# A change to a kernel

A Trainium2 kernel in raw Bass. Each change is traced through the code before it is run; then its result is given, and at the end why.

## The inputs

From the reference program:

~~~python
D_MODEL = 1024
BATCH = 1
SEQ = 512
DEPTH = 2
N_META = 16
HG_HEADS = 8
HG_KDIM = 128
HG_VDIM = 128
HG_WIDTH = HG_HEADS * HG_VDIM
HG_QK_WIDTH = HG_HEADS * HG_KDIM
CHUNK = 16
AT_HEADS = 8
AT_HEAD_DIM = 64
AT_WIDTH = AT_HEADS * 2 * AT_HEAD_DIM
MIX_WIDTH = HG_WIDTH + AT_WIDTH
Q_BLOCK = 128
ROPE_THETA = 10000.0
NORM_EPS = 1e-6
F_FLOOR = 1e-30
IN_COLS = (HG_QK_WIDTH, HG_QK_WIDTH, HG_QK_WIDTH, HG_WIDTH, HG_WIDTH,
           AT_WIDTH, AT_WIDTH, AT_WIDTH, AT_WIDTH)
IN_WIDTH = 9216
kernel_name = "hymba_hgrn2_diffattn_encoder"
_drawn_inputs = setup_inputs
def setup_inputs(seed: int = 0) -> dict:
    key = jax.random.key(seed)
    ks = jax.random.split(key, 10)
    f32 = jnp.float32
    return {
        "x": jax.random.normal(ks[0], (BATCH, SEQ, D_MODEL), f32),
        "meta_tokens": jax.random.normal(ks[1], (N_META, D_MODEL), f32),
        "norm_g": 1.0 + 0.02 * jax.random.normal(ks[2], (DEPTH, D_MODEL), f32),
        "w_in": jax.random.normal(ks[3], (DEPTH, D_MODEL, IN_WIDTH), f32) * D_MODEL ** -0.5,
        "hg_lb_logits": jax.random.normal(ks[4], (DEPTH, 2, HG_QK_WIDTH), f32),
        "hg_norm_g": 1.0 + 0.02 * jax.random.normal(ks[5], (DEPTH, HG_VDIM), f32),
        "diff_lambda": 0.1 * jax.random.normal(ks[6], (DEPTH, 4, AT_HEAD_DIM), f32),
        "diff_subln_g": 1.0 + 0.02 * jax.random.normal(ks[7], (DEPTH, 2 * AT_HEAD_DIM), f32),
        "w_out": jax.random.normal(ks[8], (DEPTH, MIX_WIDTH, D_MODEL), f32) * MIX_WIDTH ** -0.5,
        "final_norm_g": 1.0 + 0.02 * jax.random.normal(ks[9], (D_MODEL,), f32),
    }
def setup_inputs(seed=0):
    import zlib
    import numpy as np
    out = dict(_drawn_inputs(seed))
    spreads = {}
    factors = {'hg_norm_g': 4.737, 'diff_subln_g': 6.23, 'final_norm_g': 2.855}
    for name, (base, spread) in spreads.items():
        noise = np.random.default_rng([zlib.crc32(name.encode()), seed]).standard_normal(out[name].shape)
        drawn = base * np.exp(spread * noise) if base else spread * noise
        out[name] = jnp.asarray(drawn.astype(out[name].dtype))
    for name, factor in factors.items():
        out[name] = (out[name] * factor).astype(out[name].dtype)
    return out
~~~

## The kernel

This version passes the check below. Parts that the changes do not touch are left out, as marked.

~~~python
import math
from contextlib import ExitStack
import concourse.bass as bass
import numpy as np
from concourse import mybir
P = 128
DEPTH = 2
D_MODEL = 1024
N_META = 16
SEQ = 512
T = N_META + SEQ
HALF = T // 2
HG_HEADS = 8
AT_HEADS = 8
AT_HEAD_DIM = 64
HEADS = HG_HEADS + AT_HEADS
KT = D_MODEL // P
IN_TILES = 9216 // P
OUT_TILES = D_MODEL // P
NORM_EPS = 1e-6
# ... lines 21 to 26 stand in the diff
AT_TILES = ("aq", "ak", "av", "ag")
LAST = DEPTH - 1
SCALED = ("zf", "zb", "q", "v", "g", "av", "ag")
REAL_ONLY = ("q", "g", "aq", "ag", "outA", "outB", "outC")
STAGE_USE = {"zf": 0, "zb": 1, "g": 2, "aq": 0, "ak": 1, "ag": 2}
TOTALS_AT = {}
_at = 0
for _m in (2, 4, 8, 16, 32, 64, 128):
    TOTALS_AT[_m] = _at
    _at += T // _m
TOTALS = _at
EARLY_TILES = 4
EARLY_K = KT - 1
def layer_units():
    units = []
    for c in range(HEADS):
        units += [(what, c, i, c - 1) for i, what in enumerate(HG_TILES if c < HG_HEADS else AT_TILES)]
        if c == HG_HEADS + 1:
            units += [("outA", c, j, c - 1) for j in range(OUT_TILES)]
    units += [("outB", HEADS, j, HEADS - 1) for j in range(EARLY_TILES)]
    units += [("outB", HEADS, j, HEADS) for j in range(EARLY_TILES, EARLY_TILES + 2)]
    units += [("outC", HEADS, 0, HEADS)]
    return units + [("outB", HEADS, j, HEADS) for j in range(EARLY_TILES + 2, OUT_TILES)]
UNITS = layer_units()
LAYER_UNITS = len(UNITS)
FIRST_UNIT = {c: next(i for i, u in enumerate(UNITS) if u[1] == c and u[0] != "outA") for c in range(HEADS)}
OUT_A_END = max(i for i, u in enumerate(UNITS) if u[0] == "outA") + 1
OUT_B = UNITS.index(("outB", HEADS, 0, HEADS - 1))
OUT_LATE = OUT_B + EARLY_TILES
OUT_C = OUT_LATE + 2
TILE_ORDER = (EARLY_TILES, EARLY_TILES + 1, *range(EARLY_TILES), *range(EARLY_TILES + 2, OUT_TILES))
CUT_AFTER = {OUT_C: range(EARLY_TILES + 2), OUT_C + 1: (EARLY_TILES + 2,), OUT_C + 2: (EARLY_TILES + 3,)}
THIRD_UNIT = 2
WARM_UP = 18
TURN_KEYS = LEVELS + 1
HG_STEPS = LEVELS + 5
KF, KB, QB, QF = range(4)
TURNS = LEVELS - 1
PRODUCTS = LEVELS - 2
NEAR_STEP = 5
COPIES = LEVELS - 2
READY = LEVELS + 1
AT_STEPS = 2 * 6 + 1
HG_FEED = (2, 4, 5, 3, 3, 3, 3, 3, 3, 3, 3, 3, 2)
SHORT_FEED = (2, 4, 5, 3, 3, 3, 3, 3, 3, 2, 3, 3, 2)
AT_FEED = (3, 3, 3, 2, 2, 3, 2, 3, 2, 3, 2, 2, 2)
LAST_FEED = (3, 3, 3, 3, 2, 2, 2, 2, 2, 2, 2, 1, 1)
STACK_AFTER = {FIRST_UNIT[c] + (12 if c == HG_HEADS + 1 else 6): c - HG_HEADS for c in range(HG_HEADS, HEADS)}
def steps_of(c):
    return HG_STEPS if c < HG_HEADS else AT_STEPS
def mix_step(c):
    return HG_STEPS - 2 if c < HG_HEADS else 2 if c == HG_HEADS else 3
def stack_steps(l, c):
    last = 2 * query_chunks(l) - 1
    return (TURN_KEYS, TURN_KEYS + 1) if c < HG_HEADS else (last, last + 1)
def low_steps(l, c):
    last = 2 * query_chunks(l) - 1
    return (TURN_KEYS + 1, TURN_KEYS + 2) if c < HG_HEADS else (last + 1, last + 1)
def share_fed(c, s):
    if c < HG_HEADS:
        shares = SHORT_FEED if len(fed_pieces(c)) == sum(SHORT_FEED) else HG_FEED
    else:
        shares = AT_FEED if c < HEADS - 1 else LAST_FEED
    return sum(shares[:s + 1]) / sum(shares)
def fed_units(c):
    fed = [i for i, u in enumerate(UNITS) if u[3] == c]
    return fed[0], fed[-1] + 1
def pieces_per_unit(c):
    return EARLY_K if c == HEADS - 1 else KT
def carried(c):
    return min(c + 1, 3) if c < HG_HEADS - 1 else 0
def own_pieces(c):
    first, end = fed_units(c)
    pieces = [(i, k) for i in range(first, end) for k in range(pieces_per_unit(c))]
    if c == HEADS - 1:
        late = EARLY_K - 1
        two_units = [p for p in pieces if p[0] < first + 2]
        pieces = [p for p in two_units if p[1] < late] + [p for p in two_units if p[1] == late] + \
            pieces[len(two_units):]
    return pieces
# ... lines 107 to 114 left out
def units_after(c, s):
    earlier, now = pieces_by(c, s - 2), pieces_by(c, s - 1)
    last = {i: at for at, (i, k) in enumerate(fed_pieces(c)) if k == pieces_per_unit(c) - 1}
    return [i for i, at in last.items() if earlier <= at < now]
# ... lines 119 to 128 left out
def gated_by(l, what, c):
    at = l * (3 * HG_HEADS + AT_HEADS)
    if what == "ag":
        return at + 3 * HG_HEADS + c - HG_HEADS + 1
    return at + 3 * c + STAGE_USE[what] + 1
# ... lines 134 to 143 left out
def raised():
    steps, taken = {}, set()
    for i, at in sorted(LANDED.items()):
        while at in taken:
            at += 1
        steps[i] = at
        taken.add(at)
# ... lines 151 to 169 left out
def encoder_trunk(nc, x_t, w_units, norm_g, lb_logits, hg_gain, lambdas, at_gain, final_g,
# ... lines 171 to 180 left out
    with ctx:
        def sb(name, shape, dt=f32):
            return ctx.enter_context(nc.sbuf_tensor(name, shape, dt))
        def sem(name):
            return ctx.enter_context(nc.semaphore(name))
# ... lines 186 to 193 left out
        masks = sb("masks", [P, LEVELS - 1, P], i32)
        ident = sb("ident", [P, P])
        ones = sb("ones", [P, P])
# ... lines 197 to 215 left out
        k_level = qk_dec[:, 0, :, :]
        parity = sb("parity", [P, 2, P], f32r)
        q_level = sb("q_level", [P, 2, T])
# ... lines 219 to 248 left out
        pair = ctx.enter_context(nc.psum_tensor("pair", [P, 2, 512], f32))
        far = ctx.enter_context(nc.psum_tensor("far", [P, 2, 512], f32))
        main, meta = far[:, 0, :], far[:, 1, :]
# ... lines 252 to 344 left out
        halves = (slice(0, HALF), slice(HALF, T))
        comps = (slice(0, AT_HEAD_DIM), slice(AT_HEAD_DIM, P))
        both = slice(0, HALF)
        def chunk(c):
            return slice(N_META + c * P, N_META + (c + 1) * P)
        def evac_count(t):
            return t // 2 + 1
        def result(t):
            return pair if t % LAYER_UNITS == THIRD_UNIT else proj[t % 2]
        def last_out(l, j):
            own = proj[(l * LAYER_UNITS + OUT_C) % 2]
            if l == LAST:
                return (pair, own)[j % 2][:, j // 2:j // 2 + 1, :]
            return (pair, own, far, pair)[j][:, :, :]
        def squares(j):
            return slice((j % N_CHUNKS) * P, (j % N_CHUNKS + 1) * P)
        def two(ap):
            return ap.rearrange("p (h n) -> p h n", h=2)
        def block_half(x, m, half):
            first = 0 if m < N_META else N_META
            return x[:, :, first:T].rearrange("p a (b h m) -> p a b h m", h=2, m=m)[:, :, :, half, :]
        def block_totals(a, m, half):
# ... lines 367 to 370 left out
            return src.rearrange("p a (b h) -> p a b h", h=2)[:, :, :, half]
# ... lines 372 to 375 left out
        def tokens(l, what):
            return slice(N_META if short(l, what) else 0, T)
        def normed(n):
            return slice(N_META if n == DEPTH else 0, T)
# ... lines 380 to 386 left out
        def turned_out(j, half):
            other = 1 - last_unit % 2
            return ((pair[:, 0, :], pair[:, 1, :]), (main[:, :], proj[other][:, 1, :]),
                    (proj[other][:, 0, :], proj[1 - other][:, 0, :]), (pair[:, 0, :], pair[:, 1, :]))[j][half]
        def token_half(b):
            return slice(b * SEQ // 2, (b + 1) * SEQ // 2)
        def h_half(b):
            return slice(N_META + b * SEQ // 2, N_META + (b + 1) * SEQ // 2)
        def halves_of(c, first, m, cols_at, n):
            at = ops[:, c % 2, first, cols_at:cols_at + n]
            return bass.AP(tensor=at.tensor, offset=at.offset,
                           ap=[[8 * T, P], [2 * m, n // (2 * m)], [T + m, 2], [1, m]])
        def moved_halves(c, first, m):
            at = 0 if m < N_META else N_META
            whole = halves_of(c, first, m, at, T - at)
            part, blocks, half, one = whole.ap
            return bass.AP(tensor=whole.tensor, offset=whole.offset, ap=[part, half, blocks, one])
        def own_dots():
            at = dots[:, 0, :]
            return bass.AP(tensor=at.tensor, offset=at.offset, ap=[at.ap[0], [2, T // 2], [T + 1, 2]])
        def next_dots():
            at = dots[:, 0, :]
            return bass.AP(tensor=at.tensor, offset=at.offset + 1, ap=[at.ap[0], [2, T // 2], [T - 1, 2]])
        def products_done(g, lv):
            return g * PRODUCTS + lv - 1
        def facing_totals(m, first):
            at = gate_f[:, :, 0:T] if m == 1 else totals[:, :, TOTALS_AT[m]:TOTALS]
            skip = 1 if m == N_META else 0
            n_pairs = (T if m < N_META else SEQ) // (2 * m)
            across = at.ap[1][0]
            start, stride = (skip + 1, across - 1) if first == KF else (across + skip + 1, -across - 1)
            return bass.AP(tensor=at.tensor, offset=at.offset + start,
                           ap=[at.ap[0], [stride, 2], [2, n_pairs], [0, m]])
        block = ctx.enter_context(nc.Block())
        @block.sync
        def _(sp):
# ... lines 423 to 459 left out
        def _(pool):
            pool.memset(ones[:, :], 1.0).then_inc(ones_set, 1)
# ... lines 462 to 493 left out
        def _(act):
# ... lines 495 to 539 left out
            def root_rows(j):
# ... lines 541 to 543 left out
                act.activation(rows_rms[:, j:j + 1], meta[:, j:j + 1], ACT.Sqrt,
# ... lines 545 to 555 left out
            def evacuate(l, i):
                what, c, j, _ = UNITS[i]
# ... lines 558 to 566 left out
            def gate(l, i):
                what, c, _, _ = UNITS[i]
# ... lines 569 to 590 left out
            def copy_v(n):
                act.wait_ge(v_turned, n + 1)
                step(act.activation(v_main[:, :, :], main[:, :].rearrange("p (c n) -> p c n", c=4), ACT.Copy))
                act.activation(v_meta[0:N_META, :], meta[0:N_META, 0:P], ACT.Copy).then_inc(v_ready, 1)
# ... lines 595 to 605 left out
            def copy_first_level(g):
# ... lines 607 to 609 left out
                act.activation(score[:, :, :], pair[:, 0, :].rearrange("p (c n) -> p c n", c=N_CHUNKS),
# ... lines 611 to 614 left out
            def copy_keys(g, c, lv):
# ... lines 616 to 620 left out
                dst = k_level[:, lv % 2, first:T].rearrange("p (b h m) -> p b h m", h=2, m=m)
                act.activation(dst, halves_of(c, KF, m, first, T - first), ACT.Copy).then_inc(k_copied, 1)
            def copy_queries(g, c, lv):
# ... lines 624 to 628 left out
                dst = q_level[:, lv % 2, first:T].rearrange("p (b h m) -> p b h m", h=2, m=m)
                act.activation(dst, halves_of(c, QB, m, first, T - first), ACT.Copy).then_inc(q_copied, 1)
            def hgrn(l, c, s):
# ... lines 632 to 641 left out
                if s == TURN_KEYS:
                    copy_v(n)
                    act.wait_ge(k_turned, 2 * g + 1)
                    act.activation(cols[:, 0:4, :], pair[:, 0, :].rearrange("p (c n) -> p c n", c=4),
                                   ACT.Copy).then_inc(k_ready, 1)
                if s == TURN_KEYS + 1:
                    act.wait_ge(k_turned, 2 * g + 2)
                    step(act.activation(cols[:, 4:7, :],
                                        pair[:, 1, 0:3 * P].rearrange("p (c n) -> p c n", c=3), ACT.Copy))
                    act.activation(cols[0:N_META, 7, :], meta[0:N_META, 0:P], ACT.Copy)\
                        .then_inc(k_ready, 1)
                if s == HG_STEPS - 1:
# ... lines 654 to 657 left out
                    ins = act.activation(o_rows[:, 0:N_CHUNKS, :],
                                         main[:, :].rearrange("p (c n) -> p c n", c=4), ACT.Copy)
                    if chunks > N_CHUNKS:
                        step(ins)
                        ins = act.activation(o_rows[0:N_META, N_CHUNKS, :], meta[0:N_META, 0:P], ACT.Copy)
# ... lines 663 to 672 left out
            def copy_turned(a, j, chunks_before):
                rows = P if j < 4 else N_META
                act.wait_ge(p_turned, chunks_before + j + 1)
                step(act.activation(cols[:, 0:4, 0:rows],
                                    main[:, :].rearrange("p (c n) -> p c n", c=4)[:, :, 0:rows],
                                    ACT.Copy))
                act.activation(cols[0:N_META, 4, 0:rows], meta[0:N_META, 0:rows], ACT.Copy)\
                    .then_inc(pt_ready, 1)
            def attend(l, c, s):
# ... lines 682 to 686 left out
                if i < chunks:
# ... lines 688 to 691 left out
                    act.activation(two(decay[0:rows, 2 * (i % 2) + comp, :]), pair[0:rows, :, both],
# ... lines 693 to 696 left out
                if comp == 0 and 2 <= i < 2 + chunks:
# ... lines 698 to 704 left out
                    act.activation(o_rows[0:rows, j, :], meta[0:rows, 0:P], ACT.Copy, scale=inv)\
# ... lines 706 to 745 left out
            for l in range(DEPTH):
# ... lines 747 to 755 left out
                if l == 0:
                    step(act.activation(parity[:, 0, :].rearrange("p (n h) -> p n h", h=2)[:, :, 0], ones[:, 0:P // 2], ACT.Copy))
                    act.activation(parity[:, 1, :].rearrange("p (n h) -> p n h", h=2)[:, :, 1], ones[:, 0:P // 2], ACT.Copy)\
# ... lines 759 to 779 left out
                for i in range(OUT_LATE, LAYER_UNITS):
                    if i < OUT_C:
                        raise_next(l * LAYER_UNITS + i)
                    for _ in range(EARLY_TILES if i == OUT_C else 1):
# ... lines 784 to 805 left out
        def _(dve):
# ... lines 807 to 887 left out
            def evacuate(l, i):
                what, c, _, _ = UNITS[i]
# ... lines 890 to 927 left out
            def base_rows():
                dve.wait_ge(squares_summed, 1)
                dve.tensor_scalar(rows_base[:, :], main[:, 0:N_CHUNKS], D_MODEL * NORM_EPS, None, ALU.add)\
# ... lines 931 to 939 left out
            def follow(l, i):
                what, c, j, _ = UNITS[i]
# ... lines 942 to 988 left out
            def finish_turn(l, i):
                what, c, _, _ = UNITS[i]
# ... lines 991 to 1006 left out
            def copy_level(g, lv):
                dve.wait_ge(level_done, products_done(g, lv))
                src = pair[:, lv % 2, :].rearrange("p (c n) -> p c n", c=N_CHUNKS)
# ... lines 1010 to 1016 left out
            def copy_near(g):
# ... lines 1018 to 1020 left out
                dve.copy_predicated(score[:, :, :], mask, main[:, :].rearrange("p (c n) -> p c n", c=N_CHUNKS))\
                    .then_inc(near_read, 1)
            def copy_meta_levels(g):
                dve.wait_ge(level_done, products_done(g, META_LEVELS - 1))
                w = step(dve.tensor_copy(score_meta[0:N_META, 0:N_META], meta[0:N_META, N_META:2 * N_META]))
                for lv in range(2, META_LEVELS):
                    after(w)
                    ins = dve.copy_predicated(score_meta[0:N_META, 0:N_META], masks[0:N_META, lv - 1, 0:N_META],
                                              meta[0:N_META, lv * N_META:(lv + 1) * N_META])
# ... lines 1030 to 1033 left out
            def total_pairs(lv):
# ... lines 1035 to 1040 left out
                made["totals"] = step(dve.tensor_tensor(
                    totals[:, :, out_at:out_at + n_pairs],
                    block_totals(slice(0, 2), m, 0), block_totals(slice(0, 2), m, 1), ALU.mult))
# ... lines 1044 to 1059 left out
            def face_keys(g, c):
                dve.wait_ge(qk_ready, g * READY + 2)
                part, blocks, half, _ = halves_of(c, KF, 1, 0, T).ap
                keys, queries = halves_of(c, KF, 1, 0, T), halves_of(c, QB, 1, 0, T)
                keys = bass.AP(tensor=keys.tensor, offset=keys.offset, ap=[part, blocks, half])
                queries = bass.AP(tensor=queries.tensor, offset=queries.offset + half[0],
                                  ap=[part, blocks, [-half[0], 2]])
                dve.tensor_tensor(next_dots(), keys, queries, ALU.mult).then_inc(dots_ready, 1)
# ... lines 1068 to 1071 left out
            def widen_keys(g, c, lv):
# ... lines 1073 to 1079 left out
                keys = moved_halves(c, KF, m)
                dve.tensor_tensor(keys, keys, facing_totals(m, KF), ALU.mult).then_inc(k_widened, 1)
# ... lines 1082 to 1088 left out
            def chain_back(g):
# ... lines 1090 to 1092 left out
                w = step(dve.tensor_copy(state_b[:, 3, :], pair[:, 0, 3 * P:4 * P]))
                at = TOTALS_AT[P]
                for j in (2, 1, 0):
                    after(w)
                    w = step(dve.scalar_tensor_tensor(state_b[:, j, :], state_b[:, j + 1, :],
                                                      totals[:, 1, at + j:at + j + 1],
                                                      pair[:, 0, j * P:(j + 1) * P], ALU.mult, ALU.add))
            def chain_forward(g):
                dve.wait_ge(kv_done, 2 * g + 2)
                w = step(dve.tensor_copy(state_f[:, 0, :], pair[:, 1, 0:P]))
                at = TOTALS_AT[P]
                for j in range(3):
                    after(w)
                    ins = dve.scalar_tensor_tensor(state_f[:, j + 1, :], state_f[:, j, :],
                                                   totals[:, 0, at + j:at + j + 1],
                                                   pair[:, 1, (j + 1) * P:(j + 2) * P], ALU.mult, ALU.add)
# ... lines 1109 to 1122 left out
            def gate_main(l, c):
# ... lines 1124 to 1129 left out
                ins = dve.scalar_tensor_tensor(mixed_t[:, N_META:T], main[:, :], gain,
# ... lines 1131 to 1135 left out
            def gate_meta(l, c):
# ... lines 1137 to 1140 left out
                dve.scalar_tensor_tensor(mixed_t[:, 0:N_META], meta[:, 0:N_META], gain,
                                         gates[:, c % 2, 0:N_META], ALU.mult, ALU.mult).then_inc(mixed, 1)
            def hgrn(l, c, s):
# ... lines 1144 to 1153 left out
                elif s <= LEVELS:
# ... lines 1155 to 1177 left out
            def row_max(a, i, comp):
                rows = P if i < 4 else N_META
                dve.wait_ge(s_done, 2 * before(a, 5, AT_HEADS) + 2 * i + comp + 1)
                dve.tensor_reduce(neg_max[0:rows, i % 2, comp:comp + 1], pair[0:rows, :, both],
                                  axis=mybir.AxisListType.XY, op=ALU.max, negate=True)\
                    .then_inc(max_ready, 1)
            def attend(l, c, s):
# ... lines 1185 to 1194 left out
                if comp == 0 and 1 <= i < 1 + chunks:
                    j = i - 1
                    r = slice(0, P if j < 4 else N_META)
# ... lines 1198 to 1266 left out
                    follow(l, i)
                for i in range(OUT_LATE, OUT_C):
                    cut_after(l, [i])
                for i in range(OUT_C, LAYER_UNITS - (l == LAST)):
                    follow(l, i)
                    if i > OUT_C:
                        add_squares(l + 1, TILE_ORDER.index(UNITS[i][2]) - 1)
                    if l < LAST:
                        for k in CUT_AFTER.get(i, ()):
                            cut_u_low(l + 1, k)
                    cut_after(l, [i])
            add_squares(DEPTH, KT - 2)
            add_half(0)
            gain_half(0)
            base_rows()
            invert_rows(0)
            add_half(1)
            gain_half(1)
            for j in range(2):
                scale_rows(j)
            invert_rows(1)
            for j in range(2, N_CHUNKS):
                scale_rows(j)
        @block.tensor
        def _(pe):
            def piece(l, i, k):
                what, c, j, _ = UNITS[i]
                t = l * LAYER_UNITS + i
                if k == 0:
                    pe.wait_ge(lo_cut, t + 1)
                    if i == THIRD_UNIT:
                        if l > 0:
                            before_it = (l - 1) * LAYER_UNITS + OUT_C
                            pe.wait_ge(evacuated[before_it % 2], evac_count(before_it))
                    elif t >= 2:
                        pe.wait_ge(evacuated[t % 2], evac_count(t - 2))
                    if what == "outA":
                        pe.wait_ge(mix_lo_ready, l * HEADS + HG_HEADS)
                if i == OUT_B or (i == OUT_LATE and k == EARLY_K):
                    pe.wait_ge(mix_lo_ready, l * HEADS + HG_HEADS + k + 1)
                last_k = (EARLY_K if OUT_B <= i < OUT_LATE else KT) - 1
                tile = k
                if i == 0:
                    tile = tile_order(l)[k]
                    pe.wait_ge(u_lo_ready, l * KT + k + 1)
                hi, lo = (mix_hi, mix_lo) if what in ("outA", "outB") else (u_hi, u_lo)
                wh, wl = w_hi[:, t % N_CUT, tile, :], w_lo[:, t % N_CUT, tile, :]
                for w, x, p in ((wh, hi, 0), (wh, lo, 1), (wl, hi, 2)):
                    for n, cols_n in enumerate((slice(N_META, T),) if short(l, what) else halves):
                        out = result(t)[:, n, 0:SEQ if short(l, what) else HALF]
                        ins = pe.matmul(out, w, x[:, tile, cols_n],
                                        start=(k == 0 and p == 0), stop=(k == last_k and p == 2))
                if k == last_k:
                    ins.then_inc(unit_done, 1)
            def last_piece(l, tile):
                t = l * LAYER_UNITS + OUT_C
                if tile == 0:
                    pe.wait_ge(lo_cut, t + 1)
                elif tile == 1:
                    pe.wait_ge(evacuated[t % 2], evac_count(t - 2))
                elif tile == EARLY_TILES - 1 and l < LAST:
                    pe.wait_ge(last_added, l * (EARLY_TILES - 1) + 1)
                wh, wl = w_hi[:, t % N_CUT, tile, :], w_lo[:, t % N_CUT, tile, :]
                for w, x, p in ((wh, mix_hi, 0), (wh, mix_lo, 1), (wl, mix_hi, 2)):
                    for n, cols_n in enumerate((slice(N_META, T),) if l == LAST else halves):
                        out = last_out(l, tile)[:, n, 0:SEQ if l == LAST else HALF]
                        ins = pe.matmul(out, w, x[:, EARLY_K, cols_n],
                                        start=(p == 0), stop=(p == 2))
                ins.then_inc(last_done if tile < EARLY_TILES - 1 else unit_done, 1)
            def feed(l, c, s):
                for i, k in fed_pieces(c)[pieces_by(c, s - 1):pieces_by(c, s)]:
                    piece(l, i, k)
            def sum_squares(n):
                pe.wait_ge(h_sq_added, (n + 1) * (KT - 2))
                for b, keys in enumerate(halves):
                    pe.matmul(far[:, b, both], ones[:, :], sq[:, keys], start=True, stop=False)
                pe.wait_ge(h_sq, (n + 1) * KT)
                for b, keys in enumerate(halves):
                    ins = pe.matmul(far[:, b, both], ones[:, :], decay[:, (KT - 1) % 4, keys],
                                    start=False, stop=True)
# ... lines 1347 to 1354 stand in the diff
                    pe.wait_ge(lo_cut, t + 1)
                    pe.wait_ge(evacuated[t % 2], evac_count(t - 2))
                wh, wl = w_hi[:, t % N_CUT, k, :], w_lo[:, t % N_CUT, k, :]
                for w, x, p in ((wh, mix_hi, 0), (wh, mix_lo, 1), (wl, mix_hi, 2)):
                    ins = pe.matmul(proj[t % 2][:, b, 0:SEQ // 2], w, x[:, k, h_half(b)],
                                    start=(k == 0 and p == 0), stop=(k == KT - 1 and p == 2))
                if k == KT - 1:
                    ins.then_inc(half_done if b == 0 else unit_done, 1)
            def sum_squared():
                pe.wait_ge(h_sq_added, (DEPTH + 1) * (KT - 2))
                for j in range(N_CHUNKS):
                    ins = pe.matmul(main[:, j:j + 1], sq[:, chunk(j)], ones[:, 0:1], start=True, stop=True)
                ins.then_inc(squares_summed, 1)
            def sum_last(b):
                pe.wait_ge(half_squared, b + 1)
                if b == 1:
                    pe.wait_ge(root_ready, DEPTH + 2)
                for j in range(2 * b, 2 * b + 2):
                    ins = pe.matmul(meta[:, j:j + 1], decay[:, (KT - 1) % 4, chunk(j)], ones[:, 0:1],
                                    start=True, stop=True)
                ins.then_inc(last_summed, 1)
            def turn_rows(j, halves_now=(0, 1)):
                for half in halves_now:
                    if half == 0 and j == 0:
                        pe.wait_ge(gained, KT - 1)
                    if half == 1 and j % 2 == 0:
                        pe.wait_ge(tile_gained, j // 2 + 1)
                    if j == 1 and half == 0:
                        pe.wait_ge(base_ready, 1)
                    if j == 2 and half == 0:
                        pe.wait_ge(evacuated[(last_unit - 1) % 2], evac_count(last_unit - 1))
                    if j == 3:
                        pe.wait_ge(out_by_dve if half else out_by_act, 1)
                    for tile in range(4 * half, 4 * half + 4):
                        at = (tile - 4 * half) * P
                        ins = pe.transpose(turned_out(j, half)[:, at:at + P],
                                           gained_out(tile)[:, j * P:(j + 1) * P], ident[:, :])
                    ins.then_inc(out_turned, 1)
            def turn_v(l, c):
                if l == 0 and c == 0:
                    pe.wait_ge(consts_in, 16 * 6)
                t = l * LAYER_UNITS + FIRST_UNIT[c] + (3 if c < HG_HEADS else 2)
                pe.wait_ge(evacuated[t % 2], evac_count(t))
                if l * HEADS + c > 0:
                    pe.wait_ge(o_taken, l * HEADS + c)
                for j in range(N_CHUNKS):
                    pe.transpose(main[:, j * P:(j + 1) * P], v_t[:, chunk(j)], ident[:, :])
                pe.transpose(meta[0:N_META, 0:P], v_t[:, 0:N_META], ident[:, :]).then_inc(v_turned, 1)
            def near_level(l, g, n):
                if g == 0:
                    pe.wait_ge(parity_set, 1)
                if n > 0:
                    pe.wait_ge(o_taken, n)
                if n > 0 and n % HEADS == 0:
                    pe.wait_ge(mixed, n)
                pe.wait_ge(dots_cut, g + 1)
                for part, x in enumerate((dots_hi, dots_lo)):
                    for row in range(2):
                        first, last = part + row == 0, part + row == 2
                        if l < LAST:
                            pe.matmul(meta[0:N_META, N_META:2 * N_META], parity[:, row, 0:N_META],
                                      x[:, row, 0:N_META], start=first, stop=last)
                        ins = pe.matmul(main[:, :], parity[:, row, :], x[:, row, N_META:T],
                                        start=first, stop=last)
                ins.then_inc(near_done, 1)
            def level(l, g, c, lv):
                if lv >= 4:
                    pe.wait_ge(level_read, products_done(g, lv - 2))
# ... lines 1423 to 1433 stand in the diff
                for j in range(N_CHUNKS):
                    ins = pe.transpose(main[:, j * P:(j + 1) * P], o_rows[:, j, :], ident[:, :])
                ins.then_inc(o_turned, 1)
            def turn_meta(n):
                if n // HEADS == LAST:
                    return
                pe.transpose(meta[:, 0:P], o_rows[:, N_CHUNKS, :], ident[:, :])\
                    .then_inc(o_turned, 1)
            def hgrn(l, c, s):
                n, g = l * HEADS + c, l * HG_HEADS + c
                if 3 <= s <= LEVELS:
                    if s == 3:
                        if n > 0:
                            pe.wait_ge(o_taken, n)
                        if c > 0:
                            pe.wait_ge(states_ready, g)
                    if s == NEAR_STEP:
                        near_level(l, g, n)
                    level(l, g, c, s - 1)
                    if s == LEVELS:
                        if l < LAST:
                            pe.wait_ge(meta_read, g + 1)
                        pe.wait_ge(near_read, g + 1)
                        turn_v(l, c)
                elif s == TURN_KEYS:
                    pe.wait_ge(k_widened, (g + 1) * TURNS)
                    pe.wait_ge(level_read, products_done(g, LEVELS - 2))
                    for j in range(N_CHUNKS):
                        ins = pe.transpose(pair[:, 0, j * P:(j + 1) * P], ops[:, c % 2, KB, chunk(j)],
                                           ident[:, :])
                    ins.then_inc(k_turned, 1)
                    pe.wait_ge(v_ready, n + 1)
                    if c > 0:
                        turn_main(n - 1)
                elif s == TURN_KEYS + 1:
                    pe.wait_ge(level_read, products_done(g, LEVELS - 1))
                    for j in range(N_CHUNKS - 1):
                        pe.transpose(pair[:, 1, j * P:(j + 1) * P], ops[:, c % 2, KF, chunk(j)], ident[:, :])
                    pe.transpose(meta[0:N_META, 0:P], ops[:, c % 2, KF, 0:N_META], ident[:, :])\
                        .then_inc(k_turned, 1)
                    pe.wait_ge(k_ready, 2 * g + 1)
                    for j in range(N_CHUNKS):
                        ins = pe.matmul(pair[:, 0, j * P:(j + 1) * P], cols[:, j, :], v_main[:, j, :],
                                        start=True, stop=True)
                    ins.then_inc(kv_done, 1)
                elif s == TURN_KEYS + 2:
                    pe.wait_ge(k_ready, 2 * g + 2)
                    pe.matmul(pair[:, 1, 0:P], cols[:, 7, :], v_meta[:, :], start=True, stop=True)
                    for j in range(N_CHUNKS - 1):
                        ins = pe.matmul(pair[:, 1, (j + 1) * P:(j + 2) * P], cols[:, 4 + j, :],
                                        v_main[:, j, :], start=True, stop=True)
                    ins.then_inc(kv_done, 1)
                    if c > 0:
                        turn_meta(n - 1)
                elif s == HG_STEPS - 1:
                    pe.wait_ge(states_ready, g + 1)
                    if c > 0:
                        pe.wait_ge(mixed, n)
                    for j in range(N_CHUNKS):
                        out = main[:, j * P:(j + 1) * P]
                        pe.matmul(out, score[:, j, :], v_main[:, j, :], start=True, stop=False)
                        done = pe.matmul(out, ops[:, c % 2, QF, chunk(j)], state_f[:, j, :], start=False,
                                         stop=(j == 3))
                        if j < 3:
                            pe.matmul(out, ops[:, c % 2, QB, chunk(j)], state_b[:, j + 1, :],
                                      start=False, stop=True)
                        else:
                            ins = done
                    if l < LAST:
                        out = meta[:, 0:P]
                        pe.matmul(out, score_meta[:, :], v_meta[:, :], start=True, stop=False)
                        ins = pe.matmul(out, ops[:, c % 2, QB, 0:P], state_b[:, 0, :], start=False, stop=True)
                    ins.then_inc(o_done, 1)
            def attend(l, c, s):
                n, a = l * HEADS + c, l * AT_HEADS + c - HG_HEADS
                i, comp = s // 2, s % 2
                chunks, chunks_before = query_chunks(l), before(a, 5, AT_HEADS)
                if s == 0:
                    pe.wait_ge(stacked, 16 * 4 * (a + 1))
                    pe.wait_ge(stack_lo, 4 * (a + 1))
                    if c == HG_HEADS:
                        pe.wait_ge(states_ready, (l + 1) * HG_HEADS)
                if i < chunks:
                    rows = P if i < 4 else N_META
                    cs = chunk(i) if i < 4 else slice(0, N_META)
                    if s > 0:
                        pe.wait_ge(exp_done, 2 * chunks_before + s)
                    for b, keys in enumerate(halves):
                        pe.matmul(pair[0:rows, b, both], q_stack[:, comp, cs], k_stack[:, comp, keys],
                                  start=True, stop=False)
                        ins = pe.matmul(pair[0:rows, b, both], q_stack[:, comp, cs], k_low[:, comp, keys],
# ... lines 1525 to 1532 left out
                if comp == 0 and 2 <= i < 2 + chunks:
                    j = i - 2
                    pe.wait_ge(pt_ready, chunks_before + j + 1)
                    for kk in range(4):
                        pe.matmul(meta[:, 0:P], cols[:, kk, :], v_main[:, kk, :],
                                  start=(kk == 0), stop=False)
                    pe.matmul(meta[:, 0:P], cols[:, 4, :], v_meta[:, :],
                              start=False, stop=True).then_inc(pv_done, 1)
                if comp == 1 and 1 <= i < 1 + chunks:
# ... lines 1542 to 1549 left out
                    for kk in range(4):
                        pe.transpose(main[:, kk * P:kk * P + rows], p[:, chunk(kk)], ident[0:rows, 0:rows])
                    pe.transpose(meta[0:N_META, 0:rows], p[:, 0:N_META], ident[0:rows, 0:rows])\
# ... lines 1553 to 1596 left out
def packed_weights(w_in, w_out):
# ... lines 1598 to 1600 left out
    for l in range(DEPTH):
        for i, (what, c, j, _) in enumerate(UNITS):
            if what == "outC":
                tile = w_out[l][-P:].reshape(P, KT, P).transpose(1, 0, 2).reshape(D_MODEL, P)
            elif what in ("outA", "outB"):
                rows = slice(0, D_MODEL) if what == "outA" else slice(D_MODEL, 2 * D_MODEL)
                tile = w_out[l][rows, j * P:(j + 1) * P]
            else:
                at = group[what] * D_MODEL + (c % HG_HEADS) * P
                tile = w_in[l][:, at:at + P]
# ... lines 1611 to 1614 left out
def constants():
    s, t = np.meshgrid(np.arange(P), np.arange(P), indexing="ij")
    level = np.zeros((P, P), np.int64)
    for lv in range(1, LEVELS):
        level[(s ^ t) >= 2 ** (lv - 1)] = lv
    masks = np.stack([(level <= lv if lv == 1 else level == lv) for lv in range(1, LEVELS)], axis=1).astype(np.int32)
# ... lines 1621 to 1624 left out
    pair = (row % AT_HEAD_DIM) // 2
    rope[:, 0] = np.cos(ang)[pair]
    rope[:, 1] = np.sin(ang)[pair] * np.where(row % 2 == 0, -1.0, 1.0)[:, None]
    return masks, np.eye(P, dtype=np.float32), rope
# ... lines 1629 to 1659 left out
~~~

## The check

Each version is built for the chip and then run in the instruction-level simulator with its race detector on. The run must end, and the outputs must be finite and agree with the reference within bounds. A version can fail by a data race, a semaphore race, a deadlock, NaN or inf, wrong values, a read of memory that it has not written, or a refusal by the build. The simulator fills memory that was never written with NaN and refuses most reads of bytes that still belong to an earlier tile.

## Change 1, to the kernel above

~~~diff
--- before.py
+++ after.py
@@ -21,6 +21,7 @@
 F_FLOOR = 1e-30
 ROPE_THETA = 10000.0
 N_CHUNKS = SEQ // P
+HALF_CHUNK = P // 2
 LEVELS = 8
 META_LEVELS = 5
 HG_TILES = ("zf", "zb", "q", "v", "g")
@@ -1347,8 +1348,9 @@
                 ins.then_inc(h_sq_summed, 1)
             def warm_up():
                 pe.wait_ge(ones_set, 1)
-                for _ in range(WARM_UP):
-                    pe.matmul(main[:, 0:P], ones[:, :], ones[:, :], start=True, stop=True)
+                for i in range(WARM_UP):
+                    at = i % N_CHUNKS * P
+                    pe.matmul(pair[:, i // N_CHUNKS % 2, at:at + P], ones[:, :], ones[:, :], start=True, stop=True)
             def half_piece(b, k):
                 t = last_unit
                 if b == k == 0:
@@ -1423,11 +1425,18 @@
                 pe.wait_ge(k_copied, g * COPIES + lv - 1)
                 pe.wait_ge(q_copied, g * COPIES + lv - 1)
                 if lv < META_LEVELS and l < LAST:
-                    pe.matmul(meta[0:N_META, lv * N_META:(lv + 1) * N_META], k_level[:, lv % 2, 0:N_META],
+                    pe.matmul(meta[0:HALF_CHUNK, lv * N_META:(lv + 1) * N_META], k_level[:, lv % 2, 0:HALF_CHUNK],
                               q_level[:, lv % 2, 0:N_META], start=True, stop=True)
                 for j in range(N_CHUNKS):
-                    ins = pe.matmul(pair[:, lv % 2, j * P:(j + 1) * P], k_level[:, lv % 2, chunk(j)],
-                                    q_level[:, lv % 2, chunk(j)], start=True, stop=True)
+                    for half in range(2):
+                        facing = 1 - half if lv == LEVELS - 1 else half
+                        rows = slice(half * HALF_CHUNK, (half + 1) * HALF_CHUNK)
+                        at = j * P + facing * HALF_CHUNK
+                        keys = N_META + j * P + half * HALF_CHUNK
+                        ins = pe.matmul(pair[rows, lv % 2, at:at + HALF_CHUNK],
+                                        k_level[:, lv % 2, keys:keys + HALF_CHUNK],
+                                        q_level[:, lv % 2, N_META + at:N_META + at + HALF_CHUNK],
+                                        start=True, stop=True)
                 ins.then_inc(level_done, 1)
             def turn_main(n):
                 pe.wait_ge(o_scaled, n + 1)
~~~

### Trace

1. Hunks in order.
 - A constant `HALF_CHUNK = P // 2` = 64.
 - `warm_up`: its 18 matmuls leave `main[:, 0:P]` (far bank 0) and go to `pair[:, i // N_CHUNKS % 2, at:at + P]`, over both pair banks.
 - `level`, meta part: output grows from `meta[0:16, ...]` to `meta[0:64, ...]`, and the stationary operand from 16 to 64 columns of `k_level`.
 - `level`, main part: each 128x128 product per chunk becomes two 64x64 products. `level_done` still rides on the last one.

2. Warm-up trips. i=0 gives bank 0, columns 0:128; i=3 bank 0, 384:512; i=4 bank 1, 0:128; i=7 bank 1, 384:512; i=8 returns to bank 0; i=17: 17//4=4, 4%2=0, 17%4=1, so bank 0, 128:256. Both banks are written fully, 128 rows by 512 columns, with the value 128. Each fp32 output is 512 bytes inside one 2 KiB bank, which is legal.

3. Does anything lose data that warm-up formerly gave `main`? `sum_squares` writes `far[:, b, both]` (columns 0:264) with `start=True`. `turn_v` writes all four chunks of `main` before `copy_v`; `near_level` writes `main[:, :]`, 512 columns, before `copy_near`; `sum_squared` writes columns 0:4 before `base_rows`. Each printed reader of `main` has its own producer.

4. Can warm-up collide with `pair` users? The third unit writes `result(t)` = `pair` in PE program order, and matmuls complete in program order. Readers of `pair` wait on later PE increments. The call site of `warm_up` is left out; it waits only for `ones_set`, and the printed lines put no earlier live data in `pair`.

5. Main part, index check. Level lv is called with s-1 for s=3..8, so lv=2..7. `LEVELS - 1` = 7.
 - lv=2, j=0, half=0: facing=0, rows 0:64, output columns 0:64, keys 16:80, queries 16:80.
 - lv=2, half=1: rows 64:128, columns 64:128, keys 80:144, queries 80:144.
 - lv=5, j=3, half=1: at=448, keys 16+384+64=464:528, queries 464:528; T=528, so the end is exact.
 - lv=7, j=0, half=0: facing=1, rows 0:64, columns 64:128, keys 16:80, queries 80:144. half=1: rows 64:128, columns 0:64, keys 80:144, queries 16:80.
 - lv=7, j=3, half=0: at=448, queries 464:528, in bounds.

6. Are the needed elements exactly these? `level[(s ^ t) >= 2 ** (lv - 1)] = lv` gives lv=6 to s^t in 32..63 and lv=7 to 64..127. Levels 2..6 have s and t in the same 64-half, hence diagonal blocks. Level 7 has opposite halves, hence the off-diagonal blocks. The `facing` rule matches both. Row is key and column is query, as in the old product, so no transposition slipped in.

7. What of the elements no longer written? `copy_first_level` copies the whole of `pair[:, 0, :]` into `score`, stale off-diagonal quadrants included. Those are positions with s^t>=64, later replaced by the level 7 predicated copy. `copy_level` reads `pair[:, lv % 2, :]`; its mask line is left out, but the masks array is built as `level == lv`. Diagonal elements with s^t in 2..3 still come from level 2, and s^t of 0..1 from `copy_near`. No stale element survives.

8. Is the stale region ever unwritten or NaN at the first head? In layer 0 the third unit writes `pair[:, n, 0:264]` only; columns 264:512 would be unwritten without the new warm-up. Step 2 fills them with 128. Level 3 in bank 1 is the same. Level 7 in bank 1 leaves diagonal blocks from level 5. For later heads the stale data is KV products, scores or projections, all finite. The Trainium skill's PSUM page states that a first-flag matmul clears bits over bank x quadrants, not data, so the neighbouring `start=True` writes do not erase the old values.

9. Are the half outputs legal? The output starts at partition 0 or 64, M=64, K=128, N=64. The skill's TensorE page permits column tiles at output partitions 0/32/64/96, and here the operand starts at partition 0. `q_level` is default fp32; `parity` is the explicit `f32r`. The `qk_dec` declaration is left out, but a different dtype is not shown. Both half products have the full 128-row contraction, so they are not different row tiles in one bank. Nothing accumulates across them: each has `start=True, stop=True`.

10. Ordering. `level_done` is on j=3, half=1. The skill says matmuls finish in program order even over tiles, so one increment on the last covers eight. For lv>=4, `pe.wait_ge(level_read, products_done(g, lv - 2))` guards the bank reuse. For lv 2 and 3 the s=3 waits on `o_taken` and `states_ready` stand, and the new footprint lies inside the old one.

11. Meta part. For l=0, lv=2,3,4 writes rows 0:64, columns 32:48, 48:64, 64:80. `k_level[:, lv % 2, 0:64]` needs columns 16:64: the main chunk products formerly read those same columns at the same level, after the same `k_copied` wait, so they are written. The output start partition is 0.

12. Does anybody need meta rows 16:64? `copy_meta_levels` reads `meta[0:N_META, ...]`. Earlier full-row users such as `gate_meta` read columns 0:16, ahead of `mixed`, which the previous head's last step awaits before its own write; `o_taken` then guards step 3. `turn_meta` and the P-by-V products rewrite all 128 rows before a full-row read. The widened bit clearing hits quadrant 1 of that bank, yet no accumulation group is open there: the `near_level` group starts and stops inside `near_level`, and no `level` call falls within it. Extra rows hold decayed key-query products of the kind the old 128-wide blocks already formed off the mask, so no new infinity is apparent.

13. Weighing. The riskiest new access is the whole-bank read in `copy_first_level` at head 0, over quadrants that level 2 skips. It is closed by the warm-up covering `pair[:, i // N_CHUNKS % 2, at:at + P]` in 8 of its 18 trips, and the values are removed by the level 7 mask. No race, illegal operand or wrong index was found; the remaining doubt is the hidden dtype of `qk_dec` and the hidden call site. The forecast is that the version passes.

Verdict before the run: it passes the check (chance of passing: 89 in 100).

### Result

The version passed the check. It also gave the right result on a Trainium2 chip.

## Why change 1 passed

A near version read memory that it had not written, or went out of bounds:

~~~text
RuntimeError: Attempt to read data for psum tensor pair (id: 3) accessed memory that's partially uninitialized
~~~

From that version to this one:

~~~diff
--- before.py
+++ after.py
@@ -1349,6 +1349,7 @@
             def warm_up():
                 pe.wait_ge(ones_set, 1)
-                for _ in range(WARM_UP):
-                    pe.matmul(main[:, 0:P], ones[:, :], ones[:, :], start=True, stop=True)
+                for i in range(WARM_UP):
+                    at = i % N_CHUNKS * P
+                    pe.matmul(pair[:, i // N_CHUNKS % 2, at:at + P], ones[:, :], ones[:, :], start=True, stop=True)
             def half_piece(b, k):
                 t = last_unit
~~~

The easiest place to break was the whole-bank read. Each chunk's level product now writes two 64x64 blocks, so half of every 128x128 block in `pair` is skipped. The activation in `copy_first_level` still takes `pair[:, 0, :]` whole, and `copy_level` takes `pair[:, lv % 2, :]`.

At the first head, the third unit has written only `0:HALF`, columns 0:264, of each bank. In chunk 2 of bank 0, level 2 then leaves rows 0:64, columns 320:384, and rows 64:128, columns 264:320, unwritten. Chunk 3 likewise lacks both its off-diagonal blocks.

The new `pe.matmul(pair[:, i // N_CHUNKS % 2, at:at + P], ...)` fills both banks in trips 0 to 7 of 18. The near version differs only there: its warm-up writes `main`, and its run stops on `psum tensor pair` being "partially uninitialized". The message does not name the reader; it is likely `copy_first_level`. The rule, that a PSUM read must find every byte written, comes from the check and this message.

Values hold because the stale data is finite and masked. `level[(s ^ t) >= 2 ** (lv - 1)] = lv` puts levels 2 to 6 in the diagonal 64-halves and level 7 in the off-diagonal ones, which `facing` follows. The one `level_done` increment is on the last of eight matmuls, and by the skill's TensorE page matmuls complete in program order.

The trace in hindsight. The forecast was right. Step 8 decided it: it set the third unit's columns 0:264 against the full-bank read and found 264:512 unwritten without the new warm-up. The near run bears this out. Step 2 supplied the coverage, and steps 5 to 7 the block geometry and the masking.



Step 4 rested on the left-out call site of `warm_up`, step 7 on the left-out mask line of `copy_level`, and step 9 on the left-out declaration of `qk_dec`. The pass settles for this version that the build takes the 64-row outputs and operand types, and that the call comes early enough in the simulator. The separate chip run gave the right result. The near version on a chip is not run.

To carry over. When a matmul is narrowed to the blocks a mask keeps, list every read that still spans the whole PSUM bank and find, at the first head, who wrote the skipped columns with finite data; here, for the blocks that level 2 skips, only the moved warm-up did for columns 264:512.
